# A change to a kernel

A Trainium2 kernel in raw Bass. Each change is traced through the code before it is run; then its result is given, and at the end why.

## The inputs

From the reference program:

~~~python
D_MODEL = 1024
BATCH = 1
SEQ = 512
DEPTH = 2
BLOCK_Q = 128
EPS = 1e-6
SB_HEADS = 8
SB_HEAD_DIM = 64
MLA_HEADS = 8
MLA_Q_LORA = 256
MLA_KV_LORA = 128
MLA_NOPE = 64
MLA_ROPE = 32
MLA_V = 64
ROPE_THETA = 10000.0
DSA_HEADS = 8
DSA_HEAD_DIM = 64
IDX_HEADS = 8
IDX_DIM = 32
TOPK_MAX = 256
REL_BUCKETS = 32
REL_MAX_DIST = 128
N_BRANCH = 3
BRANCH_WIDTH = 512
IN_SIZES = (SB_HEADS * SB_HEAD_DIM, SB_HEADS * SB_HEAD_DIM, SB_HEADS * SB_HEAD_DIM,
            MLA_Q_LORA, MLA_KV_LORA, MLA_ROPE,
            DSA_HEADS * DSA_HEAD_DIM, DSA_HEAD_DIM, DSA_HEAD_DIM,
            IDX_HEADS * IDX_DIM, IDX_DIM, IDX_HEADS,
            BRANCH_WIDTH, BRANCH_WIDTH, BRANCH_WIDTH,
            N_BRANCH * D_MODEL)
D_IN = sum(IN_SIZES)
kernel_name = 'hybrid_sb_mla_dsa_gated_block'
_gather_rows = jax.vmap(lambda a, i: a[i])
_drawn_inputs = setup_inputs
def setup_inputs(seed: int = 0) -> dict:
    key = jax.random.key(seed)
    ks = jax.random.split(key, 17)
    f32 = jnp.float32
    def nrm(k, shape, scale):
        return jax.random.normal(k, shape, f32) * scale
    def gain(k, shape):
        return 1.0 + 0.02 * jax.random.normal(k, shape, f32)
    x = jax.random.normal(ks[0], (BATCH, SEQ, D_MODEL), f32)
    offset = jax.random.randint(ks[1], (BATCH, 1), 0, 1024, dtype=jnp.int32)
    positions = offset + jnp.arange(SEQ, dtype=jnp.int32)[None, :]
    return {
        'x': x,
        'positions': positions,
        'norm_g': gain(ks[2], (DEPTH, D_MODEL)),
        'w_in': nrm(ks[3], (DEPTH, D_MODEL, D_IN), D_MODEL ** -0.5),
        'mla_q_norm_g': gain(ks[4], (DEPTH, MLA_Q_LORA)),
        'mla_kv_norm_g': gain(ks[5], (DEPTH, MLA_KV_LORA)),
        'mla_w_uq': nrm(ks[6], (DEPTH, MLA_Q_LORA, MLA_HEADS * (MLA_NOPE + MLA_ROPE)), MLA_Q_LORA ** -0.5),
        'mla_w_ukv': nrm(ks[7], (DEPTH, MLA_KV_LORA, MLA_HEADS * (MLA_NOPE + MLA_V)), MLA_KV_LORA ** -0.5),
        'mla_q_g': gain(ks[8], (DEPTH, MLA_NOPE + MLA_ROPE)),
        'mla_k_g': gain(ks[9], (DEPTH, MLA_NOPE + MLA_ROPE)),
        'dsa_q_g': gain(ks[10], (DEPTH, DSA_HEAD_DIM)),
        'dsa_k_g': gain(ks[11], (DEPTH, DSA_HEAD_DIM)),
        'rel_bias': nrm(ks[12], (REL_BUCKETS, DSA_HEADS), 0.5),
        'gate_b': nrm(ks[13], (DEPTH, N_BRANCH, D_MODEL), 0.02),
        'w_branch': nrm(ks[14], (DEPTH, N_BRANCH, BRANCH_WIDTH, D_MODEL), BRANCH_WIDTH ** -0.5),
        'w_out': nrm(ks[15], (DEPTH, D_MODEL, D_MODEL), D_MODEL ** -0.5),
    }
def setup_inputs(seed=0):
    import zlib
    import numpy as np
    out = dict(_drawn_inputs(seed))
    spreads = {}
    factors = {'norm_g': 3.956,
     'mla_q_norm_g': 8.0,
     'mla_kv_norm_g': 8.0,
     'mla_q_g': 8.0,
     'mla_k_g': 8.0,
     'dsa_q_g': 8.0,
     'dsa_k_g': 8.0,
     'gate_b': 8.0}
    for name, (base, spread) in spreads.items():
        noise = np.random.default_rng([zlib.crc32(name.encode()), seed]).standard_normal(out[name].shape)
        drawn = base * np.exp(spread * noise) if base else spread * noise
        out[name] = __import__('jax').numpy.asarray(drawn.astype(out[name].dtype))
    for name, factor in factors.items():
        out[name] = (out[name] * factor).astype(out[name].dtype)
    return out
~~~

## The kernel

This version passes the check below. Parts that the changes do not touch are left out, as marked.

~~~python
from contextlib import ExitStack
import math
import numpy as np
import concourse.bass as bass
from concourse import mybir
ALU = mybir.AluOpType
ACT = mybir.ActivationFunctionType
F32 = mybir.dt.float32
F32R = mybir.dt.float32r
BF16 = mybir.dt.bfloat16
I32 = mybir.dt.int32
AX_X = mybir.AxisListType.X
P = 128
D = 1024
S = 512
# ... lines 16 to 29 left out
SIZES = dict(sa_q=512, sa_k=512, sa_v=512, c_q=Q_LORA, c_kv=KV_LORA, k_pe=ROPE, ds_q=512, ds_k=HD,
# ... lines 31 to 75 left out
N_MATS = 8
def slab_plan():
    plan = ["small", "ix_q", "sa_q0", "sa_k0", "sa_v0", "sa_v1",
            "ckv_dsk", "sa_q1", "ds_q0", "sa_k1", "c_q", "ds_q1", "uq", "ukv"]
    for n in range(3):
        plan += [f"z{n}_0", f"z{n}_1"]
        for half in range(2):
            plan += [f"g{n}_{2 * half}", f"g{n}_{2 * half + 1}", f"up{n}_{half}"]
    plan += [f"out{c}_{j}" for c in range(2) for j in range(2)]
    return plan
SLABS = slab_plan()
NS = len(SLABS)
SLAB_NO = {n: i for i, n in enumerate(SLABS)}
RAW, RING = 2, 2
INDEX_UNITS = [(h, t) for h in range(HEADS) for t in range(1, ST)]
N_STICK = HEADS * ST
# ... lines 92 to 101 stand in the diff
FILL_SPLIT = {"ds_q0": 5, "sa_k1": 7, "c_q": 13, "ds_q1": 17, "uq": 21, "ukv": 27}
CQ_SPLIT = 24
SEQ = (2, 3, 0, 1)
FIRST_LOADS = 10
BIAS_OUT = 4
N_GAINS = 7
class Signal:
    def __init__(self, sem, name, known):
        self.sem, self.name, self.known = sem, name, known
        self.n, self.events = 0, {}
    def tick(self, *event, by=1):
        self.n += by
        self.events[event] = self.n
        return self.sem, by
    def at(self, *event):
        return self.sem, self.known[self.name][event] if self.name in self.known else 1
def build(nc, x, positions, norm_g, w_in, q_norm_g, kv_norm_g, w_uq, w_ukv, mla_q_g, mla_k_g,
# ... lines 119 to 121 left out
    with ctx:
# ... lines 123 to 130 left out
        def place(name, shape, dt, at=None):
            size = int(np.prod(shape[1:])) * (2 if dt == BF16 else 4)
            size = (size + 31) // 32 * 32
            if at is None:
                at = cursor[0]
                cursor[0] += size
                assert cursor[0] <= base + arena_bytes, (name, cursor[0] - base)
            return nc.alloc_sbuf_tensor_at(name, shape, dt, offset=at), at + size
        def sb(name, shape, dt=F32):
            return place(name, shape, dt)[0]
# ... lines 141 to 168 left out
        sa_q_at = cursor[0]
        sa_q = sb("sa_q", [P, 4, S])
        sa_k = sb("sa_k", [P, 4, S])
# ... lines 172 to 174 left out
        q_head = place("q_head", [P, 2, S], F32, sa_q_at)[0]
        q_rs = place("q_rs", [P, S], F32, sa_q_at + 2 * tile_bytes)[0]
        k_head = place("k_head", [P, 2, S], F32, sa_q_at + 4 * tile_bytes)[0]
        v_b = place("v_b", [P, ST, BW], F32, sa_v_at)[0]
        y_dsa = place("y_dsa", [P, 4, S], F32, sa_v_at)[0]
# ... lines 180 to 184 left out
        bias = place("bias", [P, 2, STRIPS], F32, lora_at)[0]
# ... lines 186 to 191 left out
        soft, at = place("soft", [P, 3, S], F32, tmp_at)
        sp, at = place("sp", [P, 2, STRIPS], F32, at)
        gain_row = place("gain_row", [P, D], F32, at)[0]
        stick_a, end = place("stick_a", [P, 2, S], F32, at)
        probs, at = place("probs", [P, PR, S], F32, tmp_at)
        probs_t, at = place("probs_t", [P, PTR, S], F32, at)
        ix_q_hi, at = place("ix_q_hi", [P, 2, S], F32R, tmp_at)
        ix_q_lo, at = place("ix_q_lo", [P, 2, S], F32R, at)
        ix_k, at = place("ix_k_parts", [P, S], F32R, at)
        ix_relu, at = place("ix_relu", [P, 3, S], F32, at)
        assert at <= end, at - end
        ix_q = place("ix_q_parts", [P, HEADS, S], F32R, y_at)[0]
        cursor[0] = end
        assert cursor[0] <= base + arena_bytes, cursor[0] - base
        br_hi, at = place("br_hi", [P, 4, S], F32R, u_at)
        br_lo, at = place("br_lo", [P, 4, S], F32R, at)
        merged, at = place("merged", [P, KT, S], F32, at)
        assert at <= sa_v_at, (at, sa_v_at)
        gate, at = place("gate", [P, 4, S], F32, sa_v_at + 4 * S * 4)
# ... lines 211 to 216 stand in the diff
        pos_i = place("pos_i", [P, S], I32, sa_q_at)[0]
        pos_f = place("pos_f", [P, S], F32, sa_q_at + 2048)[0]
        edge = place("edge", [P, P], F32, sa_q_at + 4096)[0]
        step = place("step", [P, 4, P // 4], F32, sa_q_at + 8192)[0]
        step_f = place("step_w", [P, 32], F32, sa_q_at + 10240)[0]
        prev_f = place("prev_w", [P, 32], F32, sa_q_at + 11264)[0]
        reach = place("reach", [P, 8, S], F32, y_at)[0]
        bias_out = place("bias_out", [P, BIAS_OUT, S], F32, sa_v_at + 6 * S * 4)[0]
        take_f = place("take_f", [P, 2 * P], F32, sa_q_at + 12288)[0]
        ang = place("ang", [P, S], F32, sa_q_at + 16384)[0]
        turns = place("turns", [P, S], F32, sa_q_at + 18432)[0]
        bank = [ctx.enter_context(nc.psum_tensor(f"bank{i}", [P, S], F32)) for i in range(8)]
        NORM, Y = 6, 7
        consts_in = signal("consts_in")
        pos_in = signal("pos_in")
        x_in = signal("x_in")
# ... lines 233 to 242 left out
        dve_split = signal("dve_split")
        hi_ready = signal("hi_ready")
# ... lines 245 to 250 left out
        dense = signal("dense")
        act_evac = signal("act_evac")
# ... lines 253 to 280 left out
        gate_sig = signal("gate_sig")
        branch = signal("branch")
# ... lines 283 to 291 left out
        cleared = ctx.enter_context(nc.semaphore("cleared"))
        numbers = sorted(s.sem.num for s in signals.values())
        assert numbers == list(range(numbers[0], numbers[-1] + 1))
        def clear_signals(e):
            e.sem_clear(arrived)
            e.sem_clear(range(numbers[0], numbers[-1] + 1))
        def meet(e, n):
            e.drain().then_inc(arrived, 1)
            e.wait_ge(cleared, n)
        dense_tiles = (["ix_k", "k_pe"] + [f"nat{s}" for s in range(ST)] + ["ix_q0", "ix_q1"]
                       + ["sa_q0", "sa_q1", "sa_k0", "sa_k1"] + [FILL[i] for i in sorted(FILL)]
                       + [f"{a}{h}" for h in range(HEADS) for a in ("qh", "kh")])
        for n in range(3):
            dense_tiles += [f"z{n}_{m}" for m in range(4)]
            for half in range(2):
                dense_tiles += [f"g{n}_{4 * half + m}" for m in range(4)]
        TILE = {t: i for i, t in enumerate(dense_tiles)}
# ... lines 309 to 315 stand in the diff
            if tile.startswith("z"):
                return branch, tile + "z"
            return dve_evac, tile
# ... lines 319 to 324 stand in the diff
            if n and m == 0:
                e.wait_ge(*up_done.at(8 * n - 1))
            e.copy(br_hi[:, m, :], yt).then_inc(*merged_hi.tick("br", n, m))
        def lo_signal(name):
            return dve_split if name in DVE_SLABS else raw_used
        def on_pool(g):
            return g % 8 == 7
        def reach_of(e, g, ready):
            w = P * (g // 32 + 1)
            if g >= 8:
                e.wait_ge(*bias_mm.at(g - 8))
            e.tensor_scalar(reach[:, g % 8, 0:w], pos_f[:, 0:w], edge[:, g:g + 1], 1.0, ALU.is_le, ALU.mult
                            ).then_inc(*ready.tick(g))
        block = ctx.enter_context(nc.Block())
        @block.sync
        def _(sp_eng):
            e = sp_eng
            def pieces(name, l):
                slot = raw[:, SLAB_NO[name] % RAW, :]
# ... lines 344 to 383 left out
            def load_first(l, i):
                if i == 0:
                    e.dma_start(gain_row[:], norm_g[bass.ds(l, 1), :].to_broadcast([P, D])).then_inc(first_in[0], 16)
                for dst, src in pieces(SLABS[i], l):
                    e.dma_start(dst, src).then_inc(first_in[i], 16)
            def first_loaded(e):
                e.wait_ge(first_in[1], 16 * len(pieces(SLABS[1], 0)))
# ... lines 391 to 415 left out
            with e.Fori(0, DEPTH) as l:
                def load(name):
                    if SLAB_NO[name] >= 2 * RAW:
                        last = SLABS[SLAB_NO[name] - RAW]
                        e.wait_ge(*lo_signal(last).at(last))
                    elif name == SLABS[RAW + 1]:
                        e.wait_ge(*raw_used.at(SLABS[1]))
                    for dst, src in pieces(name, l):
                        e.dma_start(dst, src).then_inc(*raw_in[SLAB_NO[name] % RAW].tick(name, by=16))
                for name in SLABS[RAW:SLAB_NO["ukv"] + 1]:
                    load(name)
                load("z0_0")
                load("z0_1")
                for h in range(HEADS):
                    if h >= 2:
                        e.wait_ge(*row_max.at(N_SOFT // 2 + 4 * (h - 2) + ST - 1))
                    else:
                        e.wait_ge(*dense.at(f"kh{HEADS - 1}"))
# ... lines 434 to 437 left out
                for name in SLABS[SLAB_NO["z0_1"] + 1:]:
                    load(name)
                for i in range(RAW):
                    e.wait_ge(*raw_used.at(SLABS[NS - RAW + i]))
# ... lines 442 to 456 left out
        def last_use(name):
            if name == "small":
                return dense, (f"nat{ST - 1}",)
            if name.startswith("sa_v"):
                return dense, ("sa_v", int(name[-1]), ST - 1)
            if name == "ckv_dsk":
                return dense, ("ds_k",)
            if name in ("ix_q", "c_q"):
                return dense, (f"{name}1",)
            if name == "uq":
                return dense, (f"qh{HEADS - 1}",)
            if name == "ukv":
                return dense, (f"kh{HEADS - 1}",)
# ... lines 470 to 473 left out
            if name[0] in "zg":
                return dense, (f"{name[0]}{name[1]}_{2 * int(name[3]) + 1}",)
            return dense, (f"{name[:-1]}{2 * int(name[-1]) + 1}",)
        def gated(u):
            return (merge, ("sum", u)) if u < KT else (up_gated, (u,))
        def wait_ring_slot(e, name):
            s = SLAB_NO[name]
            if s >= RING:
                sig, event = last_use(SLABS[s - RING])
                e.wait_ge(*sig.at(*event))
        def split_hi(e, name, part=None):
            s, n = SLAB_NO[name], slab_size(name)
# ... lines 486 to 489 left out
            e.copy(w_hi[:, s % RING, a:b], raw[:, s % RAW, a:b]).then_inc(*hi_ready.tick(name, part or 0))
        def split_lo(e, name, part=None):
            s, n = SLAB_NO[name], slab_size(name)
# ... lines 493 to 503 left out
        def copy_parts(e, h):
            e.wait_ge(*ix_taken.at(h))
            copy = e.copy if h % 2 == 0 else e.tensor_copy
            copy(ix_q[:, h, :], bank[6 + h % 2][:, :]).then_inc(*ix_parts[h % 2].tick(h))
        @block.tensor
        def _(pe):
# ... lines 510 to 521 left out
            with pe.Fori(0, DEPTH) as l:
                def use(name):
                    pe.wait_ge(*lo_signal(name).at(name))
# ... lines 525 to 537 left out
                def project(tile, name, a, m, width=2 * P, part=None):
                    b = bank[TILE[tile] % 2] if part == 1 else tile_bank(tile)
                    ks = range(KT) if part is None else range(part * KT // 2, (part + 1) * KT // 2)
                    return three(b[0:m, :], [(hslab(name, k, a, a + m, True, width), hslab(name, k, a, a + m, False, width),
                                              h_hi[:, k, :], h_lo[:, k, :]) for k in ks], start=not part, stop=part != 0)
# ... lines 543 to 549 left out
                project("ix_k", "small", 0, P, SLAB).then_inc(*dense.tick("ix_k"))
                project("k_pe", "small", P, P, SLAB).then_inc(*dense.tick("k_pe"))
                for s in range(ST):
# ... lines 553 to 556 left out
                    mm.then_inc(*dense.tick(f"nat{s}"))
                use("ix_q")
                for j in range(2):
                    project(f"ix_q{j}", "ix_q", j * P, P).then_inc(*dense.tick(f"ix_q{j}"))
# ... lines 561 to 578 left out
                use("sa_q0")
                project("sa_q0", "sa_q0", 0, P, part=0)
                take_heads((2, 3))
                index_scores(0)
                project("sa_q0", "sa_q0", 0, P, part=1).then_inc(*dense.tick("sa_q0"))
                index_scores(1)
                take_heads((4, 5))
                project("sa_q1", "sa_q0", P, P, part=0)
                index_scores(2)
                take_heads((6, 7))
                project("sa_q1", "sa_q0", P, P, part=1).then_inc(*dense.tick("sa_q1"))
                index_scores(3)
                use("sa_k0")
                project("sa_k0", "sa_k0", 0, P, part=0)
                index_scores(4)
                project("sa_k0", "sa_k0", 0, P, part=1).then_inc(*dense.tick("sa_k0"))
                index_scores(5)
                project("sa_k1", "sa_k0", P, P).then_inc(*dense.tick("sa_k1"))
                pe.wait_ge(*ix_relu_done.at(len(INDEX_UNITS) - 1))
                for j in range(2):
                    use(f"sa_v{j}")
                    for s in range(ST):
# ... lines 601 to 605 left out
                        mm.then_inc(*dense.tick("sa_v", j, s))
                pe.wait_ge(*act_evac.at("sa_k1"))
                units = [(h, kt) for h in range(HEADS) for kt in reversed(range(ST))]
                place_of = {"c_kv": ("ckv_dsk", 0), "ds_k": ("ckv_dsk", P), "c_q0": ("c_q", 0), "c_q1": ("c_q", P)}
                for part in ("sa_q", "sa_k", "ds_q"):
# ... lines 611 to 615 left out
                def z_of(u):
                    h, kt = units[u]
                    b, w, r = bank[2 + u % 4], S - kt * P, slice(HD * (h % 2), HD * (h % 2) + HD)
                    if kt == ST - 1 and h in (4, 6):
                        pe.wait_ge(*act_evac.at(f"sa_k{h // 2}"))
                        pe.wait_ge(*act_evac.at(f"sa_q{h // 2}"))
                    if u >= 4:
                        pe.wait_ge(*stick_prob.at(u - 4))
                    elif u < 4:
                        pe.wait_ge(*act_evac.at("sa_v", u))
                    pe.matmul(b[:, 0:w], sa_k[r, h // 2, kt * P:(kt + 1) * P], sa_q[r, h // 2, kt * P:S],
# ... lines 627 to 648 left out
                uq = [w[:, SLAB_NO["uq"] % RING, 0:16 * P].rearrange("p (c h n) -> p c h n", c=2, h=HEADS) for w in (w_hi, w_lo)]
                ukv = [w[:, SLAB_NO["ukv"] % RING, 0:HEADS * P].rearrange("p (h n) -> p h n", h=HEADS) for w in (w_hi, w_lo)]
                def values_b(s):
                    b = t_bank(s)
                    q = slice(s * P, (s + 1) * P)
                    if s >= T_RING:
                        pe.wait_ge(*act_evac.at(f"v_b{s - T_RING}"))
                    else:
                        pe.wait_ge(*stick_prob.at(N_STICK - 1))
                    three(b[:, :], [(ckv_hi[:, q], ckv_lo[:, q], ukv[0][:, :, NOPE:P], ukv[1][:, :, NOPE:P])]
                          ).then_inc(*dense.tick(f"v_b{s}"))
                def prep_q(h):
                    if h == 0:
                        use("uq")
                        pe.wait_ge(*pool_work.at("c_q1lo"))
                    b = tile_bank(f"qh{h}")
                    three(b[:, :], [(uq[0][:, c, h, :], uq[1][:, c, h, :], cq_hi[:, c, :], cq_lo[:, c, :]) for c in range(2)]
                          ).then_inc(*dense.tick(f"qh{h}"))
                def prep_k(h):
                    if h == 0:
                        use("ukv")
                    b = tile_bank(f"kh{h}")
                    three(b[0:NOPE, :], [(ukv[0][:, h, 0:NOPE], ukv[1][:, h, 0:NOPE], ckv_hi[:, :], ckv_lo[:, :])]
                          ).then_inc(*dense.tick(f"kh{h}"))
                def norm_q(h):
                    pe.wait_ge(*act_evac.at(f"qh{h}sq"))
                    norm(f"qh{h}", first_qk, q_sq)
                def norm_k(h):
                    pe.wait_ge(*act_evac.at(f"kh{h}sq"))
                    pe.wait_ge(*act_evac.at(f"qh{h}ln"))
                    norm(f"kh{h}", ones, k_sq, k=QK)
                for i in range(len(units) + 3):
# ... lines 681 to 693 left out
                    if FILL.get(i - 2) in NORMED:
                        tile = FILL[i - 2]
                        pe.wait_ge(*act_evac.at(tile + "sq"))
# ... lines 697 to 702 left out
                    if i in FILL:
                        tile = FILL[i]
                        name, a = place_of[tile]
                        if a == 0:
                            use(name)
                        project(tile, name, a, P).then_inc(*dense.tick(tile))
# ... lines 709 to 743 left out
                def t_of(u):
# ... lines 745 to 748 left out
                    else:
                        pe.wait_ge(*act_evac.at(f"v_b{ST - T_RING + u}"))
# ... lines 751 to 766 left out
                for i in range(N_SOFT + AV_LAG):
                    if i < N_SOFT:
# ... lines 769 to 771 left out
                                pe.wait_ge(*y_out["stick"].at(3))
                            values_b(2 * i)
                            values_b(2 * i + 1)
                        br, h, t = soft_units[i]
                        if br == "mla" and h + 1 < HEADS:
                            if t == 0:
                                prep_k(h + 1)
                            if t == 2 and h + 2 < HEADS:
                                prep_q(h + 2)
                    if 0 <= i - T_LAG < N_SOFT:
                        t_of(i - T_LAG)
                    if i < N_SOFT and br == "mla" and h + 1 < HEADS:
                        if i == 0:
                            norm_q(1)
                        if t == 1:
                            norm_k(h + 1)
                        if t == 3 and h + 2 < HEADS:
# ... lines 789 to 797 stand in the diff
                    for half in range(2):
                        for m in range(4):
                            if m % 2 == 0:
                                use(f"g{n}_{2 * half + m // 2}")
                            project(f"g{n}_{4 * half + m}", f"g{n}_{2 * half + m // 2}", (m % 2) * P, P
                                    ).then_inc(*dense.tick(f"g{n}_{4 * half + m}"))
                        use(f"up{n}_{half}")
                        for m in range(4):
                            if n == 0 and half == 0 and m == 0:
                                pe.wait_ge(*y_out["dsa"].at(3))
                                pe.wait_ge(*row_max.at(N_SOFT - 1))
                            if ups >= 2:
                                sig, event = gated(ups - 2)
                                pe.wait_ge(*sig.at(*event))
                            if half == 0 and m == 0:
                                pe.wait_ge(*branch.at(f"z{n}_3lo"))
                            name = f"up{n}_{half}"
# ... lines 815 to 818 left out
                for c in range(2):
                    for j in range(2):
                        use(f"out{c}_{j}")
                        if c == 0:
                            pe.wait_ge(*merge.at("lo", 4 * j + 3))
                        for s in SEQ:
# ... lines 825 to 829 left out
                            name = f"out{c}_{j}"
# ... lines 831 to 836 left out
        def _(e):
# ... lines 838 to 847 left out
            def first_hi(e, setup=False):
# ... lines 849 to 851 left out
                n = slab_size(SLABS[0])
                e.copy(w_hi[:, 0, 0:n], raw[:, 0, 0:n]).then_inc(*(setup_stat if setup else x_stat).tick("first_hi"))
# ... lines 854 to 875 left out
            for G in range(S // 16):
# ... lines 877 to 889 left out
                e.copy(bias_out[:, G % BIAS_OUT, 0:w], bank[G % 8][:, 0:w]).then_inc(*bias_evac.tick(G))
            meet(e, 1)
            with e.Fori(0, DEPTH) as l:
                def hi(s, part=None):
                    split_hi(e, SLABS[s], part)
                hi(1)
                for i in range(2 * ST):
                    s, j = i // 2, i % 2
                    e.wait_ge(*x_turned.at(i))
                    e.copy(h_hi[:, 4 * j:4 * j + 4, s * P:(s + 1) * P],
                           bank[i][:, :].rearrange("p (k q) -> p k q", k=4)).then_inc(*h_hi_done.tick(i))
                e.wait_ge(*dense.at("k_pe"))
                e.activation(k_sq[64:96, :], dbank("k_pe")[64:96, :], ACT.Square).then_inc(*act_evac.tick("k_pe"))
                hi(2)
                def copy_sa(part, j):
                    e.wait_ge(*dense.at(f"{part}{j}"))
                    dst = sa_q if part == "sa_q" else sa_k
                    e.copy(dst[:, j, :], dbank(f"{part}{j}")[:, :]).then_inc(*act_evac.tick(f"{part}{j}"))
# ... lines 908 to 919 left out
                copy_sa("sa_q", 0)
# ... lines 921 to 924 left out
                copy_sa("sa_q", 1)
# ... lines 926 to 928 left out
                copy_sa("sa_k", 0)
                index_relus(5)
                copy_sa("sa_k", 1)
                hi(5)
                hi(6)
                for s in range(ST):
                    e.wait_ge(*dense.at("sa_v", 1, s))
                    e.copy(sa_v[:, s, :], bank[2 + s][:, :]).then_inc(*act_evac.tick("sa_v", s))
                hi(7)
                def rs_of(tile, n, dst, scale=1.0):
                    e.wait_ge(*norm_sum.at(tile))
                    e.activation(dst, bank[NORM][:, :], ACT.Ln, bias=stat[:, 60:61], scale=1.0 / n
                                 ).then_inc(*act_evac.tick(tile + "ln"))
                    e.wait_ge(*act_evac.at(tile + "ln"))
                    b = 0.0 if scale == 1.0 else stat[:, 61:62] if scale == HD ** -0.5 else stat[:, 62:63]
                    e.activation(dst, dst, ACT.Exp, scale=-0.5, bias=b).then_inc(*act_evac.tick(tile + "rs"))
                def sq_q(h):
                    e.wait_ge(*dense.at(f"qh{h}"))
                    e.wait_ge(*norm_sum.at(f"qh{h - 1}" if h else "ds_q3"))
                    e.activation(q_sq[:, :], dbank(f"qh{h}")[:, :], ACT.Square).then_inc(*act_evac.tick(f"qh{h}sq"))
                def sq_k(h):
                    e.wait_ge(*dense.at(f"kh{h}"))
                    if h:
                        e.wait_ge(*norm_sum.at(f"kh{h - 1}"))
                    e.activation(k_sq[0:NOPE, :], dbank(f"kh{h}")[0:NOPE, :], ACT.Square).then_inc(*act_evac.tick(f"kh{h}sq"))
# ... lines 954 to 965 left out
                for i in range(len(units) + 5):
# ... lines 967 to 981 left out
                    if i == CQ_SPLIT:
                        for c in range(2):
                            e.wait_ge(*dve_evac.at(f"c_q{c}"))
                            e.copy(cq_hi[:, c, :], cq_out[c][:, :]).then_inc(*act_evac.tick(f"cq_hi{c}"))
                    tile = FILL.get(i - 1)
                    if tile in NORMED:
                        if tile == "ds_q2":
                            e.wait_ge(*pool_work.at("c_q1lo"))
                        e.wait_ge(*dense.at(tile))
# ... lines 991 to 993 left out
                        e.activation(norm_sq[:, :], dbank(tile)[:, :], ACT.Square).then_inc(*act_evac.tick(tile + "sq"))
# ... lines 995 to 1016 left out
                    if i == 4:
                        e.wait_ge(*dve_evac.at("c_kv"))
                        e.copy(ckv_hi[:, :], norm_out[:, :]).then_inc(*act_evac.tick("ckv_hi"))
# ... lines 1020 to 1028 left out
                for i in range(N_SOFT + AV_LAG + 1):
                    u = i - AV_LAG - 1
                    if 0 <= u and u % 8 == 7:
# ... lines 1032 to 1034 left out
                        e.copy(dst, bank[Y][:, :]).then_inc(*y_out["mla" if pair < 4 else "dsa"].tick(pair % 4))
                    if i < N_SOFT:
                        br, h, t = soft_units[i]
                        exp_of(i)
                        if i < 2:
                            for s in (2 * i, 2 * i + 1):
                                e.wait_ge(*dense.at(f"v_b{s}"))
                                e.copy(v_b[:, s, :], t_bank(s)[:, :]).then_inc(*act_evac.tick(f"v_b{s}"))
                        if br == "mla" and h + 1 < HEADS:
                            if i == 0:
                                rs_q(1)
                            if t == 0:
                                sq_k(h + 1)
                            if t == 1:
                                rs_k(h + 1)
                            if t == 2 and h + 2 < HEADS:
                                sq_q(h + 2)
                            if t == 3 and h + 2 < HEADS:
                                rs_q(h + 2)
                    u = i - T_LAG
                    if 0 <= u < N_SOFT and soft_units[u][0] == "dsa":
                        w = P * (soft_units[u][2] + 1)
                        e.wait_ge(*probs_turned.at(u))
                        e.wait_ge(*pv_done.at("soft", u - PTR))
# ... lines 1059 to 1075 stand in the diff
                            br_split(e, l, n, m - 1)
                    br_split(e, l, n, 3)
                    for half in range(2):
                        for m in range(4):
                            mm = 4 * half + m
                            e.wait_ge(*dense.at(f"g{n}_{mm}"))
                            g = 8 * n + mm
                            if g >= 4:
                                e.wait_ge(*merge.at("sum", g - 4))
                            e.activation(gate[:, m, :], dbank(f"g{n}_{mm}")[:, :], ACT.Sigmoid,
                                         bias=gain[:, N_GAINS + g:N_GAINS + 1 + g]).then_inc(*gate_sig.tick(f"g{n}_{mm}"))
                            if m % 2:
                                hi(nxt)
                                nxt += 1
                        if n == 2:
                            for m in range(4 * half, 4 * half + 4):
                                e.wait_ge(*merge.at("sum", 16 + m))
                                e.copy(m_hi[:, m, :], merged[:, m, :]).then_inc(*merged_hi.tick(m))
                        if nxt < NS:
                            hi(nxt)
                            nxt += 1
                e.preload_act_table_set("natural_log_exp_and_others")
                while nxt < NS:
                    hi(nxt)
                    nxt += 1
# ... lines 1101 to 1104 left out
        def _(e):
            def next_start(e, s, stats, mine):
                sq, r0, v, t, r = (stat[:, i + s:i + s + 1] for i in (0, 8, 24, 28, 12))
                e.wait_ge(*stats.at("rs", s))
                e.tensor_scalar(v, sq, 1.0 / D, EPS, ALU.mult, ALU.add).then_inc(*mine.tick("rms v", s))
                e.tensor_tensor(t, r0, r0, ALU.mult).then_inc(*mine.tick("rms t0", s))
                e.wait_ge(*mine.at("rms t0", s))
                e.tensor_tensor(t, t, v, ALU.mult).then_inc(*mine.tick("rms t1", s))
                e.wait_ge(*mine.at("rms t1", s))
                e.tensor_scalar(t, t, -0.5, 1.5, ALU.mult, ALU.add).then_inc(*mine.tick("rms t2", s))
                e.wait_ge(*mine.at("rms t2", s))
                e.tensor_tensor(r, r0, t, ALU.mult).then_inc(*mine.tick("rms r", s))
                e.wait_ge(*mine.at("rms r", s))
                e.wait_ge(first_in[0], 16 * FIRST_LOADS)
                e.scalar_tensor_tensor(xn[:, s, :], x_sb[:, s, :], r, gain_row[:, :], ALU.mult, ALU.mult)
            e.memset(step_f[:, :], 0.0).then_inc(*setup_dve.tick("z0"))
# ... lines 1121 to 1136 left out
            def angles(e):
                e.tensor_scalar(ang[hi_rows, :], pos_f[hi_rows, :], inv_freq[hi_rows, :], None, ALU.mult).then_inc(*setup_dve.tick("a0"))
# ... lines 1139 to 1143 left out
                e.tensor_scalar(stat[hi_rows, 58:59], phase[hi_rows, :], 1.0 / tau, None, ALU.mult).then_inc(*setup_dve.tick("ph"))
                e.wait_ge(*setup_dve.at("ph"))
                magic = 1.5 * 2.0 ** 23
                e.tensor_scalar(turns[hi_rows, :], ang[hi_rows, :], 1.0 / tau, stat[hi_rows, 58:59], ALU.mult, ALU.add).then_inc(*setup_dve.tick("t0"))
# ... lines 1148 to 1152 left out
                for i, c in enumerate((c1, c2, c3)):
                    e.scalar_tensor_tensor(ang[hi_rows, :], turns[hi_rows, :], -c, ang[hi_rows, :], ALU.mult, ALU.add
# ... lines 1155 to 1168 left out
            e.tensor_scalar(cos_sin[hi_rows, :], ang[hi_rows, :], sign[hi_rows, :], None, ALU.mult).then_inc(*setup_dve.tick("cs"))
# ... lines 1170 to 1172 left out
            with e.Fori(0, DEPTH) as l:
# ... lines 1174 to 1182 left out
                e.wait_ge(*dense.at("ix_k"))
                e.tensor_copy(ix_k[:, :], dbank("ix_k")[:, :]).then_inc(*dve_evac.tick("ix_k hi"))
                e.wait_ge(*dve_evac.at("ix_k hi"))
                low = slice(2 * IDX_DIM, P)
                e.tensor_tensor(ix_k[low, :], dbank("ix_k")[low, :], ix_k[low, :].bitcast(F32), ALU.subtract
                                ).then_inc(*dve_evac.tick("ix_k"))
                e.wait_ge(*act_evac.at("k_pe"))
                b = dbank("k_pe")
                e.scalar_tensor_tensor(k_rope[64:96, :], b[64:96, :], gain[64:96, 4:5], cos_sin[64:96, :],
                                       ALU.mult, ALU.mult).then_inc(*dve_evac.tick("kr0"))
                e.scalar_tensor_tensor(norm_out[64:96, :], b[96:P, :], gain[96:P, 4:5], cos_sin[96:P, :],
                                       ALU.mult, ALU.mult).then_inc(*dve_evac.tick("k_pe"))
# ... lines 1195 to 1197 left out
                for s in range(ST):
                    b = dbank(f"nat{s}")
                    e.wait_ge(*dense.at(f"nat{s}"))
                    e.tensor_copy(ds_v[:, s, :], b[:, 0:HD]).then_inc(*dve_evac.tick("dv", s))
                    e.tensor_scalar(ix_w[:, s, :], b[:, P:P + HEADS], HEADS ** -0.5, None, ALU.mult
                                    ).then_inc(*dve_evac.tick(f"nat{s}"))
                for j in range(2):
                    e.wait_ge(*dense.at(f"ix_q{j}"))
                    e.tensor_copy(ix_q_hi[:, j, :], dbank(f"ix_q{j}")[:, :]).then_inc(*dve_evac.tick(f"ix_q{j}hi"))
                    e.wait_ge(*dve_evac.at(f"ix_q{j}hi"))
                    e.tensor_tensor(ix_q_lo[:, j, :], dbank(f"ix_q{j}")[:, :], ix_q_hi[:, j, :].bitcast(F32), ALU.subtract
# ... lines 1209 to 1211 left out
                for u, (h, t) in enumerate(INDEX_UNITS):
# ... lines 1213 to 1217 left out
                    if h == 0:
                        e.tensor_scalar(dst, src, wt, None, ALU.mult).then_inc(*score_sum.tick(u))
                    else:
                        e.wait_ge(*score_sum.at(u - 3))
                        e.scalar_tensor_tensor(dst, src, wt, dst, ALU.mult, ALU.add).then_inc(*score_sum.tick(u))
# ... lines 1223 to 1238 left out
                def normed(tile, dst, rs):
                    g = gain_of.get(tile, 5)
                    e.scalar_tensor_tensor(dst, dbank(tile)[:, :], gain[:, g:g + 1], rs, ALU.mult, ALU.mult
                                           ).then_inc(*dve_evac.tick(tile))
                def head_q(h):
                    e.wait_ge(*act_evac.at(f"qh{h}rs"))
                    if h >= 2:
                        e.wait_ge(*logits.at(4 * (h - 2) + 3))
                    e.scalar_tensor_tensor(q_head[:, h % 2, :], dbank(f"qh{h}")[:, :], gain[:, 3:4], q_rs[:, :],
                                           ALU.mult, ALU.mult).then_inc(*dve_evac.tick(f"qh{h}"))
                    e.wait_ge(*dve_evac.at(f"qh{h}"))
                    qr = q_head[64:P, h % 2, :]
                    e.tensor_tensor(qr, qr, cos_sin[64:P, :], ALU.mult).then_inc(*dve_evac.tick(f"qh{h}rope"))
                def head_k(h):
                    e.wait_ge(*act_evac.at(f"kh{h}rs"))
                    if h >= 2:
                        e.wait_ge(*logits.at(4 * (h - 2) + 3))
                    e.scalar_tensor_tensor(k_head[0:NOPE, h % 2, :], dbank(f"kh{h}")[0:NOPE, :], gain[0:NOPE, 4:5],
                                           k_rs[0:NOPE, :], ALU.mult, ALU.mult).then_inc(*dve_evac.tick(f"kh{h}"))
                for i in range(len(units) + 5):
# ... lines 1259 to 1262 left out
                    if 0 <= i - 1 < len(units):
# ... lines 1264 to 1269 left out
                        e.scalar_tensor_tensor(sp[:, h % 2, SOFF[kt]:SOFF[kt] + w], bank[2 + u % 4][:, 0:w], STICK_SCALE,
                                               soft[:, u % 3, 0:w], ALU.mult, ALU.max).then_inc(*stick_sp.tick(u))
                    if i < len(units):
# ... lines 1273 to 1276 left out
                        e.tensor_scalar(soft[:, i % 3, 0:w], bank[2 + i % 4][:, 0:w], STICK_SCALE, CLIP, ALU.mult, ALU.min
# ... lines 1278 to 1289 left out
                    if tile in NORMED and tile != "c_q0":
                        e.wait_ge(*act_evac.at(tile + "rs"))
                        if tile == "c_kv":
                            normed(tile, norm_out[:, :], norm_rs[:, :])
                        elif tile == "ds_k":
                            normed(tile, ds_k[:, :], norm_rs[:, :])
                        elif tile == "c_q1":
                            normed("c_q0", cq_out[0][:, :], norm_rs[:, :])
                            normed("c_q1", cq_out[1][:, :], norm_rs[:, :])
                        else:
                            normed(tile, ds_q[:, int(tile[-1]), :], norm_rs[:, :])
                for t in range(1, ST):
                    r = slice(OFF[t], OFF[t] + P * (t + 1))
                    e.wait_ge(*topk.at("replace", TOPK // 8 - 1, t))
                    e.tensor_scalar(chosen[:, r], score[:, r], TAKEN, 1.0, ALU.is_equal, ALU.subtract
                                    ).then_inc(*topk.tick("chosen", t))
                def inverse(u):
                    e.wait_ge(*probs_exp.at(u))
# ... lines 1308 to 1314 stand in the diff
                        negated = stat[:, 16 + i % 4:17 + i % 4]
                        e.wait_ge(*logits.at(i))
                        if i >= 4:
                            e.wait_ge(*probs_exp.at(i - 4))
                        if br == "mla":
                            e.tensor_reduce(negated, s_bank(i)[:, 0:w], AX_X, ALU.max, negate=True
                                            ).then_inc(*row_max.tick(i))
                        else:
                            if t == 0:
                                e.wait_ge(*bias_in[h % 2].at(h))
                            e.wait_ge(*probs_turned.at(i - PR))
                            top = stat[:, 12 + i % 4:13 + i % 4]
                            e.tensor_tensor_reduce(out=probs[:, i % PR, 0:w], in0=s_bank(i)[:, 0:w],
                                                   in1=bias[:, h % 2, OFF[t]:OFF[t] + w], scale=1.0, scalar=TAKEN,
                                                   op0=ALU.add, op1=ALU.max, accum_out=top).then_inc(*row_max.tick("max", i))
                            e.wait_ge(*row_max.at("max", i))
                            e.tensor_scalar(negated, top, -1.0, None, ALU.mult).then_inc(*row_max.tick(i))
                    if 0 <= i - 1 < N_SOFT:
                        inverse(i - 1)
                    u = i - T_LAG
                    if 0 <= u < N_SOFT and soft_units[u][0] == "mla":
                        w = P * (soft_units[u][2] + 1)
                        e.wait_ge(*probs_turned.at(u))
                        if u >= PTR:
                            e.wait_ge(*pv_done.at("soft", u - PTR))
                        e.tensor_copy(probs_t[:, u % PTR, 0:w], t_bank(u)[:, 0:w]).then_inc(*probs_t_ready["mla"].tick(u))
                    if i - 1 in SPLIT_Z:
                        split_lo(e, *SPLIT_Z[i - 1])
                    if i < N_SOFT and br == "mla" and h + 1 < HEADS:
                        if t == (0 if h else 1):
                            head_q(h + 1)
                        if t == 2:
                            head_k(h + 1)
                ups = 0
                for n in range(3):
                    for m in range(4):
                        tile = f"z{n}_{m}"
# ... lines 1352 to 1358 stand in the diff
                        if n == 2 and m == 0:
                            e.wait_ge(*y_out["dsa"].at(3))
                        e.tensor_tensor(yt, yt, zs, ALU.mult).then_inc(*branch.tick(tile + "y"))
                        e.wait_ge(*merged_hi.at("br", n, m))
                        e.tensor_tensor(br_lo[:, m, :], yt, br_hi[:, m, :].bitcast(F32), ALU.subtract
                                        ).then_inc(*branch.tick(tile + "lo"))
                    for half in range(2):
                        for m in range(4 * half, 4 * half + 4):
                            e.wait_ge(*up_done.at(ups))
                            e.wait_ge(*gate_sig.at(f"g{n}_{m}"))
                            b = bank[2 + ups % 2]
                            if n == 0:
                                e.tensor_tensor(merged[:, m, :], gate[:, m % 4, :], b[:, :], ALU.mult).then_inc(*merge.tick("sum", ups))
                            else:
                                g = gate[:, m % 4, :]
                                e.tensor_tensor(g, g, b[:, :], ALU.mult).then_inc(*up_gated.tick(ups))
# ... lines 1375 to 1392 left out
        def _(e):
            def first_lo(e, stats):
                n = slab_size(SLABS[0])
# ... lines 1396 to 1404 left out
            with e.Fori(0, DEPTH) as l:
                def lo(s):
                    split_lo(e, SLABS[s])
# ... lines 1408 to 1418 left out
                for i in range(len(units) + 4):
# ... lines 1420 to 1432 left out
                    if i == 5:
                        e.wait_ge(*act_evac.at("ckv_hi"))
                        e.tensor_tensor(ckv_lo[:, :], norm_out[:, :], ckv_hi[:, :].bitcast(F32), ALU.subtract
                                        ).then_inc(*pool_work.tick("ckv_lo"))
                    if i == CQ_SPLIT + 1:
                        for c in range(2):
                            e.wait_ge(*act_evac.at(f"cq_hi{c}"))
                            e.tensor_tensor(cq_lo[:, c, :], cq_out[c][:, :], cq_hi[:, c, :].bitcast(F32), ALU.subtract
                                            ).then_inc(*pool_work.tick(f"c_q{c}lo"))
                def rope_k(h):
                    e.wait_ge(*act_evac.at(f"kh{h}rs"))
                    if h >= 2:
                        e.wait_ge(*logits.at(4 * (h - 2) + 3))
                    e.tensor_tensor(k_head[64:P, h % 2, :], k_rope[64:P, :], k_rs[64:P, :], ALU.mult
                                    ).then_inc(*pool_work.tick(f"kh{h}rope"))
                e.wait_ge(*prob_masked.at(N_STICK - 1))
                rope_k(0)
                e.wait_ge(*pool_work.at("kh0rope"))
                for i in range(N_SOFT + 1):
                    if i:
                        u = i - 1
                        w = P * (soft_units[u][2] + 1)
                        e.wait_ge(*row_inv.at(u))
                        e.tensor_scalar(probs[:, u % PR, 0:w], probs[:, u % PR, 0:w], stat[:, 24 + u % 4:25 + u % 4], 1.0,
                                        ALU.mult, ALU.mult).then_inc(*probs_normed.tick(u))
                    if i < N_SOFT:
                        br, h, t = soft_units[i]
                        if br == "mla" and h + 1 < HEADS and t == 2:
                            e.wait_ge(*probs_normed.at(i - 1))
                            rope_k(h + 1)
                            e.wait_ge(*pool_work.at(f"kh{h + 1}rope"))
                for s in range(SLAB_NO["z0_1"] + 1, NS):
                    lo(s)
                first_lo(e, x_stat)
                meet(e, l + 2)
    return {n: s.events for n, s in signals.items()}
_INS = ["x", "positions", "norm_g", "w_in", "mla_q_norm_g", "mla_kv_norm_g", "mla_w_uq", "mla_w_ukv",
        "mla_q_g", "mla_k_g", "dsa_q_g", "dsa_k_g", "rel_bias", "gate_b", "w_branch", "w_out"]
def program(nc, arrays, known):
    args = [nc.dram_tensor(n, a.shape, mybir.dt.from_np(a.dtype), kind="ExternalInput").ap() for n, a in arrays.items()]
    out = nc.dram_tensor("out_dram", (1, S, D), F32, kind="ExternalOutput").ap()
    bias_dram = nc.dram_tensor("bias_dram", (HEADS, S, S), F32).ap()
    return build(nc, *args, out, bias_dram, known)
def kernel(**inputs):
    import concourse.bacc as bacc
    from concourse.bass_utils import run_bass_kernel_spmd
    arrays = {f"in_{n}": np.ascontiguousarray(inputs[n]) for n in _INS}
    arrays["in_consts"] = constants()
    known = program(bacc.Bacc("TRN2", target_bir_lowering=False, num_devices=1), arrays, {})
    nc = bacc.Bacc("TRN2", target_bir_lowering=False, num_devices=1)
    program(nc, arrays, known)
    r = run_bass_kernel_spmd(nc, [arrays], core_ids=[0])
    return r.results[0]["out_dram"]
~~~

## The check

Each version is built for the chip and then run in the instruction-level simulator with its race detector on. The run must end, and the outputs must be finite and agree with the reference within bounds. A version can fail by a data race, a semaphore race, a deadlock, NaN or inf, wrong values, a read of memory that it has not written, or a refusal by the build. The simulator fills memory that was never written with NaN and refuses most reads of bytes that still belong to an earlier tile.

## Change 1, to the kernel above

~~~diff
--- before.py
+++ after.py
@@ -92,10 +92,13 @@
 N_SOFT = 2 * HEADS * ST
 S_RING, T_RING = 2, 2
 T_LAG, AV_LAG = 3, 5
-DVE_SLABS = SLABS[8:16]
+DVE_SLABS = SLABS[8:18]
 PR, PTR = 4, 4
 SPLIT_Z = {N_SOFT // 2 + 8: ("z0_0", 0), N_SOFT // 2 + 10: ("z0_0", 1),
-           N_SOFT // 2 + 12: ("z0_1", 0), N_SOFT // 2 + 14: ("z0_1", 1)}
+           N_SOFT // 2 + 12: ("z0_1", 0), N_SOFT // 2 + 14: ("z0_1", 1),
+           N_SOFT - 5: ("g0_0", 0), N_SOFT - 3: ("g0_0", 1),
+           N_SOFT - 1: ("g0_1", 0), N_SOFT + 1: ("g0_1", 1)}
+FILL_Z = {N_SOFT // 2 + 14: 0, N_SOFT // 2 + 17: 1, N_SOFT // 2 + 20: 2, N_SOFT // 2 + 23: 3}
 FILL = {1: "c_kv", 3: "sa_q2", 5: "ds_k", 7: "sa_q3", 9: "ds_q0", 11: "sa_k2", 13: "ds_q1", 15: "sa_k3",
         17: "c_q0", 20: "c_q1", 24: "ds_q2", 27: "ds_q3"}
 NORMED = [FILL[i] for i in sorted(FILL) if not FILL[i].startswith("sa")]
@@ -211,6 +214,7 @@
         z_sig, at = place("z_sig", [P, 2, S], F32, at)
         m_lo, at = place("m_lo", [P, KT, S], F32R, at)
         assert at <= base + arena_bytes, at - base
+        z_raw = place("z_raw", [P, 4, S], F32, sa_q_at)[0]
         xn = place("xn", [P, ST, D], F32, u_at)[0]
         x_sq = place("x_sq", [P, D], F32, sa_v_at + 4 * S * 4)[0]
         m_hi = place("m_hi", [P, KT, S], F32R, y_at)[0]
@@ -309,7 +313,7 @@
         def dbank(tile):
             return bank[TILE[tile] % 2]
         def reader(tile):
-            if tile.startswith(("sa_q", "sa_k")):
+            if tile.startswith(("sa_q", "sa_k", "z0")):
                 return act_evac, tile
             if tile.startswith("g"):
                 return gate_sig, tile
@@ -319,6 +323,8 @@
         def hslab(name, kt, a, b, hi=True, width=2 * P):
             t = w_hi if hi else w_lo
             return t[:, SLAB_NO[name] % RING, kt * width + a:kt * width + b]
+        def z_of_branch(n, m):
+            return z_raw[:, m, :] if n == 0 else dbank(f"z{n}_{m}")[:, :]
         def br_split(e, l, n, m):
             yt = (y[:, 4 * n + m, :] if n < 2 else y_dsa[:, m, :])
             e.wait_ge(*branch.at(f"z{n}_{m}y"))
@@ -789,9 +795,14 @@
                             norm_q(h + 2)
                     if 0 <= i - AV_LAG < N_SOFT:
                         av_of(i - AV_LAG)
+                    if i in FILL_Z:
+                        m = FILL_Z[i]
+                        if m % 2 == 0:
+                            use(f"z0_{m // 2}")
+                        project(f"z0_{m}", f"z0_{m // 2}", (m % 2) * P, P).then_inc(*dense.tick(f"z0_{m}"))
                 ups = 0
                 for n in range(3):
-                    for m in range(4):
+                    for m in range(4 if n else 0):
                         if m % 2 == 0:
                             use(f"z{n}_{m // 2}")
                         project(f"z{n}_{m}", f"z{n}_{m // 2}", (m % 2) * P, P).then_inc(*dense.tick(f"z{n}_{m}"))
@@ -1059,17 +1070,22 @@
                         e.copy(probs_t[:, u % PTR, 0:w], t_bank(u)[:, 0:w]).then_inc(*probs_t_ready["dsa"].tick(u))
                     if i in SPLIT_Z:
                         split_hi(e, *SPLIT_Z[i])
+                    if i - 1 in FILL_Z:
+                        m = FILL_Z[i - 1]
+                        e.wait_ge(*dense.at(f"z0_{m}"))
+                        e.copy(z_raw[:, m, :], dbank(f"z0_{m}")[:, :]).then_inc(*act_evac.tick(f"z0_{m}"))
                 e.preload_act_table_set("sigmoid_and_others")
                 ups = 0
-                nxt = SLAB_NO["z0_0"] + 2
+                nxt = SLAB_NO["z0_0"] + 4
                 for n in range(3):
                     for m in range(4):
-                        e.wait_ge(*dense.at(f"z{n}_{m}"))
+                        if n:
+                            e.wait_ge(*dense.at(f"z{n}_{m}"))
                         if 4 * n + m >= 2:
                             pn, pm = divmod(4 * n + m - 2, 4)
                             e.wait_ge(*branch.at(f"z{pn}_{pm}z"))
-                        e.activation(z_sig[:, m % 2, :], dbank(f"z{n}_{m}")[:, :], ACT.Sigmoid).then_inc(*gate_sig.tick("z", n, m))
-                        if m % 2:
+                        e.activation(z_sig[:, m % 2, :], z_of_branch(n, m), ACT.Sigmoid).then_inc(*gate_sig.tick("z", n, m))
+                        if m % 2 and n:
                             hi(nxt)
                             nxt += 1
                         if m:
@@ -1308,7 +1324,7 @@
                     if u >= 4:
                         e.wait_ge(*probs_normed.at(u - 4))
                     e.reciprocal(stat[:, 24 + u % 4:25 + u % 4], stat[:, 20 + u % 4:21 + u % 4]).then_inc(*row_inv.tick(u))
-                for i in range(N_SOFT + T_LAG):
+                for i in range(N_SOFT + T_LAG + 2):
                     if i < N_SOFT:
                         br, h, t = soft_units[i]
                         w = P * (t + 1)
@@ -1352,7 +1368,7 @@
                         e.wait_ge(*gate_sig.at("z", n, m))
                         zs = z_sig[:, m % 2, :]
                         yt = (y[:, 4 * n + m, :] if n < 2 else y_dsa[:, m, :])
-                        e.tensor_tensor(zs, zs, dbank(tile)[:, :], ALU.mult).then_inc(*branch.tick(tile + "z"))
+                        e.tensor_tensor(zs, zs, z_of_branch(n, m), ALU.mult).then_inc(*branch.tick(tile + "z"))
                         e.wait_ge(*branch.at(tile + "z"))
                         if n == 0 and m == 0:
                             e.wait_ge(*y_out["mla"].at(3))
~~~

### Trace

1. The hunks, in order.
   - Constants: `DVE_SLABS` becomes `SLABS[8:18]`. `SPLIT_Z` gains `g0_0` and `g0_1`. `FILL_Z` is new.
   - `z_raw`, [P,4,S] F32, is placed at `sa_q_at`.
   - `reader`: `z0` tiles are now released by `act_evac`.
   - `z_of_branch` is new.
   - PE: the `z0_*` projections move into the soft loop; the branch loop skips n=0.
   - ACT: copies bank to `z_raw`, `nxt` starts 4 past `z0_0`, and the n=0 waits and `hi` calls go.
   - DVE: the soft loop is two trips longer, and the product reads `z_of_branch`.

2. Numbers. HEADS=8 and ST=4 (`INDEX_UNITS`, four heads pairs by the bias layout) give N_SOFT=64. `FILL_Z` is {46:0, 49:1, 52:2, 55:3}. `SPLIT_Z` keys are 40, 42, 44, 46 for z0, then 59, 61 for `g0_0` and 63, 65 for `g0_1`. Slab numbers from `slab_plan`: small 0, ds_q0 8, ukv 13, z0_0 14, z0_1 15, g0_0 16, g0_1 17, up0_0 18. `SLABS[8:18]` is therefore ds_q0 through g0_1.

3. Do all split trips run? ACT's loop is `range(N_SOFT + AV_LAG + 1)`, trips 0..69, so key 65 is met. DVE uses `i - 1 in SPLIT_Z`, needing trip 66; `range(N_SOFT + T_LAG + 2)` gives 0..68. Trip 66 was in the old range too. In the added trips, `inverse(i - 1)` is guarded by `0 <= i - 1 < N_SOFT`, and the copy by `0 <= u < N_SOFT`. Closed.

4. Who else owns `z_raw`'s bytes? It covers 8192 bytes from `sa_q_at`. `q_head` holds the first 4096 and `q_rs` the next 2048; `k_head` starts at 8192, just past it. Does ACT overwrite live `q_head`? The copy of tile 0, at ACT trip 47, waits `dense.at("z0_0")`, which PE issues at trip 46. The last MLA logits, which read `q_head`, are at PE trip 31. The Trainium skill's TensorE page says MATMULs start and complete in program order, so that wait covers the reads. `q_rs` was read by DVE's `head_q(7)`, whose output the logits needed. Closed by `e.wait_ge(*dense.at(f"z0_{m}"))`.

5. Who writes `z_raw` before it is read? ACT writes rows m=0..3 at trips 47, 50, 53, 56. ACT's Sigmoid reads them after `exp_of(61)`, whose wait `row_max.at(61)` follows DVE's wait `probs_exp.at(57)`, an ACT increment later than all four copies. DVE's `tensor_tensor(zs, zs, z_of_branch(n, m), ...)` follows `gate_sig.at("z", n, m)`, incremented by that later Sigmoid. Both operands there are SBUF F32, legal for DVE. ACT reading PSUM and writing SBUF is legal. Next-layer writes of `sa_q` come after `meet`. Closed.

6. Banks of z0: `dbank` alternates banks 0 and 1, and TILE numbers are unchanged. For the g0 tiles that follow, `reader("z0_m")` now gives `act_evac, tile`, ticked by the new copy. The copy is the last PSUM reader of z0, since both later readers use `z_raw`. The body of `tile_bank` is left out. On the printed lines this closes.

7. Can the early z0 projections hang? PE trip 46 needs `use("z0_0")`, produced by DVE trips 41 and 43. PE trip 52 needs `z0_1`, from DVE trips 45 and 47. Those splits do not need PE trips beyond their own. SP loads g0_0 after `row_max` up to 32+4·5+3=55 and after z0_0's `dve_split`; ACT splits it at trip 59. `wait_ring_slot` for g0_0 waits `dense` of `z0_1`, PE trip 49. For g0_1 it waits `z0_3`, PE trip 55. No cycle.

8. ACT `hi` accounting. `nxt` starts at 18, with 16 and 17 done through `SPLIT_Z`. In branch n=0, `if m % 2 and n:` skips two calls. The hi halves are thus written once per slab. Closed.

9. Lo accounting. Which engine makes the low parts of slabs 16 and 17? DVE does now, through `split_lo(e, *SPLIT_Z[i - 1])` at trips 60, 62, 64, 66. Pool's loop is not in the diff: `for s in range(SLAB_NO["z0_1"] + 1, NS): lo(s)`, starting at 16. `lo` is just `split_lo(e, SLABS[s])`. Pool therefore also splits g0_0 and g0_1. Before, `DVE_SLABS` ended at 15, exactly where Pool began. Now two engines do the same two slabs. Part of `split_lo`'s body is left out, but no printed line skips a slab on Pool.

10. Which semaphore does the duplicate increment? Consumers use `lo_signal(name)`, which returns `dve_split` for any name in `DVE_SLABS`, so producers tick that signal. Pool is traced after DVE. Let D be DVE's per-layer total. Pool's ticks then give D+1 for g0_0 and D+2 for g0_1, and `self.events[event] = self.n` overwrites matching entries. PE's `use("g0_0")`, and SP's wait before loading up0_0, would then ask for D+1.

11. Is that count ordered? Pool reaches `lo(16)` after `row_inv.at(63)`, which DVE increments in trip 64 before its own g0_1 part 0 split. DVE's increments of trips 64 and 66 and Pool's two increments have no wait between them. The count D+1 can be reached as DVE D plus Pool 1, or as DVE D−1 plus Pool 2. In the second case g0_1's last DVE half is still missing. One wait can be met by different increments.

12. Data of the duplicate. For g0_0, DVE trips 60 and 62 precede `inverse(63)` on DVE's strict FIFO, so Pool's rewrite of `w_lo` slot 0 comes behind that increment, and the bytes are the same. For g0_1, Pool's `lo(17)` writes all of `w_lo` slot 1, while DVE writes its halves at trips 64 and 66 with nothing printed between them. It also reads `w_hi`, whose second half ACT writes at trip 65. That is an unordered overlap, one Pool instruction later.

13. Do the values matter? Both engines compute the same subtraction, so a finite wrong value is not the first symptom. No wait asks for more than the total available, so a hang does not follow either.

14. Weighing. The z0 move itself holds; its riskiest new access, ACT's write of `z_raw` over `q_head`, closes through `dense`. The fault is the unchanged Pool range against the wider `DVE_SLABS`. First met is Pool's increment of `dve_split` for g0_0 beside DVE's for g0_1, a semaphore with two unordered producers. The data race over `w_lo` slot 1 follows closely and could be reported instead. The forecast is a semaphore race.

Verdict before the run: it fails with a semaphore race (chance of passing: 5 in 100).

### Result

The version failed with a data race.

~~~text
RaceCondition: Single-core race (core 0)
READ(w_hi_63) without proper synchronization with prior op WRITE(w_hi_63) which is Activation instruction #420, but this READ is only synchronized with Activation instructions through #417.
Prior Instruction I-5349 : ACT TensorCopy out=[dt.float32r@w_hi_63_set+3136:[[4224, 128], [1, 1024]]] in=[dt.float32@raw_62_set+3136:[[4224, 128], [1, 1024]]]  update:S[hi_ready]++1
Current Instruction I-7757 :  PL TensorTensor wait:S[hi_ready]>=26 out=[dt.float32r@w_lo_64_set+2112:[[4224, 128], [1, 2048]]] in=[dt.float32@raw_62_set+2112:[[4224, 128], [1, 2048]], dt.float32@w_hi_63_set+2112:[[4224, 128], [1, 2048]]] op=AluOpType.subtract  update:S[dve_split]++1
~~~

## Trying a fix

Steps 9 and 12 found it: Pool still runs `lo(17)` on `g0_1`. Its full-width read waits only for part 0, `hi_ready>=26`; Activation #420 writes the second half, at +3136. Pool's range must begin past `g0_1`, leaving both gate slabs to the vector engine.

~~~diff
--- before.py
+++ after.py
@@ -1478,5 +1478,5 @@
                             rope_k(h + 1)
                             e.wait_ge(*pool_work.at(f"kh{h + 1}rope"))
-                for s in range(SLAB_NO["z0_1"] + 1, NS):
+                for s in range(SLAB_NO["g0_1"] + 1, NS):
                     lo(s)
                 first_lo(e, x_stat)
~~~

Pool then starts at `up0_0`, slab 18, the first name outside `DVE_SLABS`, so it neither reads half-written `w_hi` nor increments `dve_split`. The halves of `g0_0` and `g0_1` keep one producer, with a wait per half. The load of `up0_0` still follows `dve_split`. The remaining risk is a hidden fault: `z_raw` may share bytes with a tile placed on a left-out line. The printed order makes a pass likely. Chance of passing: 83 in 100.

The patched version passed the check.

The pass confirms that ending Pool's duplicate work on `g0_0` and `g0_1` cures the fault, and it shows no clash of `z_raw` with a left-out tile; the patched version was not run on a chip. The patch gives up nothing of the change. "the first name outside `DVE_SLABS`" is false: slabs 0 to 7 lie outside too; `up0_0` is the first past its end. The try's "a wait per half" rests on left-out lines of `split_lo`.

## Why change 1 failed

A read must be ordered after the write of every byte that it takes; the message applies that rule, and the Trainium skill's architecture page calls unsynchronised concurrent access a real hazard. Before the change ACT wrote each of these slabs whole with `hi(nxt)`, so one tick covered every byte. On a chip a stale high half would make Pool's low half wrong, though the vector engine may overwrite it; the harm is not settled.

The trace in hindsight. Step 9 reached the cause, and step 12 named the pair: "It also reads `w_hi`, whose second half ACT writes at trip 65." Step 14 then ranked the semaphore first, because the duplicate of `g0_0` comes earlier.

Step 11's early count D+1 belongs to `g0_0`, whose halves, as step 12 shows, are finished before Pool starts on it. That mixed count lets no unfinished `g0_0` data through, whereas the `w_hi` read is a plain unordered access. The count is still open to a race of its own: on the printed lines, Pool's second increment is ordered neither after the wait for D+1 nor after the vector engine's last increment that the wait counts. No run shows that race.

Step 13, "Both engines compute the same subtraction", is false when Pool reads a stale second half. `part or 0` in the printed `split_hi`, set beside Pool's unpartitioned `split_lo(e, SLABS[s])`, showed that one tick no longer stands for the whole slab.

The second suspect, Pool ticking `dve_split`, and the overlap over `w_lo` slot 1 are gone from the patched version as well, since Pool starts past the end of `DVE_SLABS`. The message, not the pass, singles out the `w_hi` read.

To carry over. When slabs move from one engine's whole-slab loop to another engine's halves, check that the old loop's range shrinks with the move and that every remaining read of a whole slab waits for both halves. Trace an unordered read of data as well as a mixed semaphore count, since either can be the fault that is reported first.
